# A change to a kernel

A Trainium2 kernel in Tile. Each change is traced through the code before it is run; then its result is given, and at the end why.

## The inputs

From the reference program:

~~~python
D_MODEL = 1024
BATCH = 1
SEQ = 512
DEPTH = 4
GRID_W = 64
CTX_LEN = 256
N_MIXERS = 3
EPS = 1e-6
GLA_HEADS = 4
GLA_DK = D_MODEL // 2
GLA_DV = D_MODEL
GLA_HK = GLA_DK // GLA_HEADS
GLA_HV = GLA_DV // GLA_HEADS
GLA_GATE_RANK = 16
GLA_TAU = 16.0
GLA_CHUNK = 64
ATT_HEAD_DIM = 64
ATT_Q_HEADS = D_MODEL // ATT_HEAD_DIM
ATT_KV_HEADS = 4
ATT_GROUP = ATT_Q_HEADS // ATT_KV_HEADS
ATT_Q_WIDTH = ATT_Q_HEADS * ATT_HEAD_DIM
ATT_KV_WIDTH = ATT_KV_HEADS * ATT_HEAD_DIM
ATT_SCALE = ATT_HEAD_DIM ** -0.5
WINDOW = 128
ATT_BLOCK = 128
ROPE_PAIRS = ATT_HEAD_DIM // 4
ROPE_BASE = 10000.0
RNN_WIDTH = 1280
RNN_HEADS = 10
RNN_HD = RNN_WIDTH // RNN_HEADS
CONV_W = 4
CONV_LEFT = 2
LRU_C = 8.0
kernel_name = 'hybrid_gla_swa_rglru_prefix_dit'
_drawn_inputs = setup_inputs
def setup_inputs(seed: int = 0) -> dict:
    key = jax.random.key(seed)
    keys = iter(jax.random.split(key, 32))
    def normal(shape, scale):
        return jax.random.normal(next(keys), shape, jnp.float32) * scale
    d = D_MODEL
    n_a = len(range(0, DEPTH, N_MIXERS))
    n_b = len(range(1, DEPTH, N_MIXERS))
    n_c = len(range(2, DEPTH, N_MIXERS))
    a_pow_c = jax.random.uniform(next(keys), (n_c, 2, RNN_WIDTH), jnp.float32, 0.9, 0.999)
    s = a_pow_c ** (1.0 / LRU_C)
    c_lam = jnp.log(s) - jnp.log1p(-s)
    return {
        'x': normal((BATCH, SEQ, d), 1.0),
        'c': normal((BATCH, d), 1.0),
        'ctx': normal((BATCH, CTX_LEN, d), 1.0),
        'c_ctx': normal((d,), 1.0),
        'w_mod': normal((DEPTH, d, 3 * d), 0.5 * d ** -0.5),
        'b_mod': normal((DEPTH, 3 * d), 0.02),
        'g_pre': 1.0 + normal((DEPTH, d), 0.05),
        'g_post': 1.0 + normal((DEPTH, d), 0.05),
        'a_w_in': normal((n_a, d, 2 * GLA_DK + 2 * GLA_DV), d ** -0.5),
        'a_w_g1': normal((n_a, 2, d, GLA_GATE_RANK), d ** -0.5),
        'a_w_g2': normal((n_a, 2, GLA_GATE_RANK, GLA_DK), GLA_GATE_RANK ** -0.5),
        'a_b_g': normal((n_a, 2, GLA_DK), 0.1),
        'a_g_head': 1.0 + normal((n_a, GLA_HEADS, GLA_HV), 0.05),
        'a_w_out': normal((n_a, GLA_DV, d), GLA_DV ** -0.5),
        'b_w_in': normal((n_b, d, 2 * ATT_Q_WIDTH + 2 * ATT_KV_WIDTH), d ** -0.5),
        'b_sink': normal((n_b, ATT_Q_HEADS), 0.5),
        'b_w_out': normal((n_b, ATT_Q_WIDTH, d), ATT_Q_WIDTH ** -0.5),
        'c_w_in': normal((n_c, d, 2 * RNN_WIDTH), d ** -0.5),
        'c_conv_w': normal((n_c, CONV_W, RNN_WIDTH), CONV_W ** -0.5),
        'c_conv_b': normal((n_c, RNN_WIDTH), 0.02),
        'c_w_ra': normal((n_c, 2, RNN_HEADS, RNN_HD, RNN_HD), RNN_HD ** -0.5),
        'c_b_ra': normal((n_c, 2, RNN_WIDTH), 0.02),
        'c_w_ri': normal((n_c, 2, RNN_HEADS, RNN_HD, RNN_HD), RNN_HD ** -0.5),
        'c_b_ri': normal((n_c, 2, RNN_WIDTH), 0.02),
        'c_lam': c_lam,
        'c_w_out': normal((n_c, RNN_WIDTH, d), RNN_WIDTH ** -0.5),
    }
def setup_inputs(seed=0):
    import zlib
    import numpy as np
    out = dict(_drawn_inputs(seed))
    spreads = {}
    factors = {'a_b_g': 2.959, 'b_sink': 8.0, 'c_conv_b': 2.714, 'c_b_ra': 64.0, 'c_b_ri': 29.356}
    for name, (base, spread) in spreads.items():
        noise = np.random.default_rng([zlib.crc32(name.encode()), seed]).standard_normal(out[name].shape)
        drawn = base * np.exp(spread * noise) if base else spread * noise
        out[name] = jnp.asarray(drawn.astype(out[name].dtype))
    for name, factor in factors.items():
        out[name] = (out[name] * factor).astype(out[name].dtype)
    return out
~~~

## The kernel

This version passes the check below. Parts that the changes do not touch are left out, as marked.

~~~python
import math
from contextlib import ExitStack
import numpy as np
import concourse.bass as bass
import concourse.tile as tile
from concourse import mybir
from concourse.masks import make_identity
from concourse._compat import with_exitstack
F32 = mybir.dt.float32
F32R = mybir.dt.float32r
BF16 = mybir.dt.bfloat16
AF = mybir.ActivationFunctionType
ALU = mybir.AluOpType
AX = mybir.AxisListType
PSUM = bass.MemoryType.PSUM
DRAM = bass.MemoryType.DRAM
P = 128
D = 1024
KC = D // P
TL, TC = 512, 256
T = TL + TC
NLAT, NCTX = TL // P, TC // P
EPS = 1e-6
GRID_W = 64
NEG = -1e30
GH, GDK, GDV = 4, 128, 256
LEVELS = (1, 2, 4, 8, 16, 32, 64, 128)
AH, ADH, AKV = 16, 64, 4
RW, RB = 1280, 10
CTX0 = TL
C_LEV = 0
C_M16 = C_LEV + 5 * 32
C_SEL = C_M16 + 128
C_COS = C_SEL + 2
C_SIN = C_COS + TL
C_ROT = C_SIN + TL
C_BAND = C_ROT + 128
C_END = C_BAND + 256
def constants():
# ... lines 40 to 51 left out
    row = np.repeat(np.arange(rows, dtype=np.float32), GRID_W)
    col = np.tile(np.arange(GRID_W, dtype=np.float32), rows)
# ... lines 54 to 66 left out
def view(ap, off, dims):
    return bass.AP(tensor=ap.tensor, offset=ap.offset + off, ap=[list(ap.ap[0])] + [list(d) for d in dims])
@with_exitstack
def body(ctx: ExitStack, tc: tile.TileContext, I, out, layers=(0, 1, 2, 3), dump=None):
    nc = tc.nc
    V, S, G, PE = nc.vector, nc.scalar, nc.gpsimd, nc.tensor
    cp = ctx.enter_context(tc.tile_pool(name="cp", bufs=1))
    wp = ctx.enter_context(tc.tile_pool(name="wp", bufs=2))
    pj = ctx.enter_context(tc.tile_pool(name="pj", bufs=2, space=PSUM))
    mx = ctx.enter_context(tc.tile_pool(name="mx", bufs=2, space=PSUM))
    sc = ctx.enter_context(tc.tile_pool(name="sc", bufs=2, space=PSUM))
    dr = ctx.enter_context(tc.tile_pool(name="dr", bufs=1, space=DRAM))
    def pjt():
        return pj.tile([P, 512], F32, name="pjt", tag="pj")
    def mxt():
        return mx.tile([P, 512], F32, name="mxt", tag="mx")
    def sct():
        return sc.tile([P, 2, 512], F32, name="sct", tag="sc")
    ident = cp.tile([P, P], F32, name="ident")
    make_identity(nc, ident)
    msk = cp.tile([P, C_COS], F32, name="msk")
    nc.scalar.dma_start(msk, I["const"][:, :C_COS])
    sel = cp.tile([P, 2, P], F32, name="sel")
    V.tensor_copy(sel, msk[:, C_SEL : C_SEL + 2].unsqueeze(2).to_broadcast([P, 2, P]))
    nhalf = cp.tile([P, 1], F32, name="nhalf")
    G.memset(nhalf, -0.5)
    ones1 = cp.tile([1, 32], F32, name="ones1")
    G.memset(ones1, 0.0)
    G.memset(ones1[:, 0:2], 1.0)
    with tc.tile_pool(name="small", bufs=1) as sp:
        r1 = sp.tile([64, P], F32, name="r1")
# ... lines 98 to 101 left out
        r2 = sp.tile([110, P], F32, name="r2")
        nc.scalar.dma_start(r2[0:40, :], I["c_conv_w"].rearrange("o j (b p) -> (o j b) p", p=P))
        nc.scalar.dma_start(r2[40:50, :], I["c_conv_b"].rearrange("o (b p) -> (o b) p", p=P))
        nc.scalar.dma_start(r2[50:70, :], I["c_b_ra"].rearrange("o d (b p) -> (o d b) p", p=P))
        nc.scalar.dma_start(r2[70:90, :], I["c_b_ri"].rearrange("o d (b p) -> (o d b) p", p=P))
        nc.scalar.dma_start(r2[90:110, :], I["c_lam"].rearrange("o d (b p) -> (o d b) p", p=P))
        ps = mxt()
        PE.transpose(ps[:, 0:64], r1, ident[:64, :64])
        PE.transpose(ps[:, 64:174], r2, ident[:110, :110])
        sm = cp.tile([P, 174], F32, name="sm")
        V.tensor_copy(sm, ps[:, 0:174])
    cw = sm[:, 64:104]
    cb = sm[:, 104:114]
    lam = sm[:, 154:174]
    hb = cp.tile([P, 40], F32, name="hb")
    V.tensor_scalar(hb, sm[:, 114:154], 0.5, None, op0=ALU.mult)
    cs = cp.tile([P, 16], F32, name="cs")
    S.activation(cs, sm[:, 0:16], AF.Tanh, scale=0.5)
    V.scalar_tensor_tensor(cs, cs, 1.0, sm[:, 0:16], op0=ALU.add, op1=ALU.mult)
    sT = cp.tile([P, KC, 32], F32, name="sT")
    G.memset(sT, 0.0)
    V.tensor_scalar(sT[:, :, 0:2], cs.rearrange("p (j k) -> p k j", j=2), 0.5, None, op0=ALU.mult)
    spt = cp.tile([P, 20], F32, name="spt")
    S.activation(spt, lam, AF.Abs)
    S.activation(spt, spt, AF.Exp, scale=-1.0)
    S.activation(spt, spt, AF.Ln, bias=1.0)
    spm = cp.tile([P, 20], F32, name="spm")
    V.tensor_scalar(spm, lam, 0.0, -1.0, op0=ALU.min, op1=ALU.mult)
    V.tensor_tensor(spt, spt, spm, op=ALU.add)
    sp4 = cp.tile([P, 20], F32, name="sp4")
    V.tensor_scalar(sp4, spt, -4.0, None, op0=ALU.mult)
    sp2 = cp.tile([P, 20], F32, name="sp2")
    V.tensor_scalar(sp2, spt, 2.0, None, op0=ALU.mult)
    Rh = cp.tile([P, KC, T], F32R, name="Rh")
    Rl = cp.tile([P, KC, T], F32R, name="Rl")
    OG = cp.tile([P, KC, T], F32, name="OG")
    gpt = cp.tile([P, 2, D], F32, name="gpt")
    cnt = [0]
    def raw():
        return wp.tile([P, 4, 256], F32, name="raw", tag="raw")
    def loadw(pieces, kc=KC):
        W = max(o + n for _, o, n in pieces)
        wh = wp.tile([P, KC, 256], F32R, name="wh", tag="wh")
        wl = wp.tile([P, KC, 256], F32R, name="wl", tag="wl")
        for k0 in range(0, kc, 4):
            kn = min(4, kc - k0)
            r = raw()
            for src, o, n in pieces:
                nc.sync.dma_start(
                    r[:, 0:kn, o : o + n],
                    src[k0 * P : (k0 + kn) * P, :].rearrange("(k p) n -> p k n", p=P),
                )
            split(wh[:, k0 : k0 + kn, :W], wl[:, k0 : k0 + kn, :W], r[:, 0:kn, :W])
        return wh, wl
    def split(h, l, x):
        S.copy(h, x)
        cnt[0] += 1
        e = G if cnt[0] % 3 == 0 else V
        e.tensor_tensor(l, x, h.bitcast(F32), op=ALU.subtract)
    def passes(ps, a, b, kc, rk):
        n = 0
        for k in range(kc):
            for u, v in ((0, 0), (0, 1), (1, 0)):
                PE.matmul(ps, a(u, k), b(v, k), start=(n == 0), stop=(n == 3 * kc - 1))
                n += 1
    STREAM = {"lat": (0, TL), "ctx": (CTX0, TC)}
    def ws(w, c0, stream):
        t0, n = STREAM[stream]
        R = (Rh, Rl)
        ps = pjt()
        passes(
            ps[:, :n],
            lambda u, k: w[u][:, k, c0 : c0 + P],
            lambda v, k: R[v][:, k, t0 : t0 + n],
            KC, None,
        )
        return ps[:, :n]
    def ts(wk, kc, rk, tts):
        ps = pjt()
        for n, tt in enumerate(tts):
            passes(
                ps[:, n * 256 : (n + 1) * 256],
                lambda u, k: rk(u, k)[:, tt * P : (tt + 1) * P],
                lambda v, k: wk(v, k),
                kc, None,
            )
        return ps.rearrange("p (c n) -> p c n", c=2)
    def tsw(w, tts):
        R = (Rh, Rl)
        return ts(lambda v, k: w[v][:, k, :], KC, lambda u, k: R[u][:, k, :], tts)
    AB = {}
    def mod_part(i, n, sink):
        r2 = []
        for half in range(2):
            r = raw()
            nc.sync.dma_start(
                r,
                I["w_mod"][i, half * 512 : (half + 1) * 512, n * 256 : (n + 1) * 256].rearrange(
                    "(k p) n -> p k n", p=P
                ),
            )
            r2.append(r)
        bm = wp.tile([1, 256], F32, name="bm", tag="bm", bufs=1)
        nc.sync.dma_start(bm, I["b_mod"][i : i + 1, n * 256 : (n + 1) * 256])
        ps = mxt()
        PE.matmul(ps[0:32, 0:256], ones1, bm, start=True, stop=False, skip_group_check=True)
        for k in range(KC):
            g = k % 4
            PE.matmul(
                ps[32 * g : 32 * g + 32, 0:256], sT[:, k, :], r2[k // 4][:, k % 4, :],
                start=(k < 4 and g != 0), stop=(k >= 4), skip_group_check=True,
            )
        sink(ps[:, 0:256])
    def mod_ss(i, n):
        if n == 0:
            AB[i] = cp.tile([P, 16, 2], F32, name="modT", tag="modT", bufs=2)
        mt = AB[i]
        def sink(ps):
            mp = wp.tile([P, 256], F32, name="mp", tag="mp")
            S.copy(mp, ps)
            pt = mxt()
            for c in range(2):
                PE.transpose(pt[:, c * P : (c + 1) * P], mp[:, c * P : (c + 1) * P], ident)
            V.tensor_reduce(
                mt[:, 2 * n : 2 * n + 2, :],
                pt[:, 0:256].rearrange("p (c g w) -> p c w g", c=2, g=4)[:, :, 0:2, :],
                axis=AX.X, op=ALU.add,
            )
            if n == 7:
                gpre = sm[:, 16 + 8 * i : 24 + 8 * i]
                for j in range(2):
                    V.scalar_tensor_tensor(
                        mt[:, 8:16, j], mt[:, 8:16, j], 1.0, gpre, op0=ALU.add, op1=ALU.mult
                    )
        mod_part(i, n, sink)
    def mod_gate(i, n):
        def sink(ps):
            gb = wp.tile([P, 256], F32, name="gb", tag="gb", bufs=1)
            nc.sync.dma_start(
                gb, I["g_post"][i : i + 1, n * 256 : (n + 1) * 256].to_broadcast([P, 256])
            )
            mp = wp.tile([P, 256], F32, name="mp", tag="mp")
            V.tensor_tensor(mp, ps, gb, op=ALU.mult)
            pt = mxt()
            for j in range(2):
                PE.matmul(pt[:, j * 256 : (j + 1) * 256], sel[:, j, :], mp, start=True, stop=True)
            S.copy(gpt[:, :, n * 256 : (n + 1) * 256], pt.rearrange("p (j n) -> p j n", j=2))
        mod_part(i, 8 + n, sink)
    pending = []
    def background(n):
        for _ in range(n):
            if pending:
                f, a = pending.pop(0)
                f(*a)
    def rstd_of(pool, ss, n, name):
        w = ss.shape[1]
        r = pool.tile([P, w], F32, name=name, tag=name, bufs=4)
        G.tensor_scalar(r, ss, 1.0 / n, EPS, op0=ALU.mult, op1=ALU.add)
        G.tensor_tensor(r, r, nhalf.to_broadcast([P, w]), op=ALU.pow)
        return r
    def pre_norm(pool, i, xs, xn_of):
        for j, (stream, tts) in enumerate((("ctx", (4, 5)), ("lat", (0, 1, 2, 3)))):
# ... lines 264 to 266 left out
            for tt in tts:
                xn[tt] = xn_of(tt)
                ss = pool.tile([P, 1], F32, name="ssx", tag="ssx", bufs=4)
# ... lines 270 to 272 left out
            for k in range(KC):
# ... lines 274 to 276 left out
                h = pool.tile([P, 512], F32, name="hT", tag="hT", bufs=2)
# ... lines 278 to 282 left out
                V.tensor_tensor(
                    Rl[:, k, t0 : t0 + n], h[:, :n], Rh[:, k, t0 : t0 + n].bitcast(F32), op=ALU.subtract
                )
    def finish(i, w_out, kc, extra, last, final, xsrc, xdst):
        tts_all = (0, 1, 2, 3) if last else (4, 5, 0, 1, 2, 3)
        pairs = ((0, 1), (2, 3)) if last else ((4, 5), (0, 1), (2, 3))
        nt = TL if last else T
        with tc.tile_pool(name=f"fin{i}", bufs=1, reuse_waits="tile") as fp:
            for k in range(KC):
                S.copy(Rh[:, k, :nt], OG[:, k, :nt])
                V.tensor_tensor(
                    Rl[:, k, :nt], OG[:, k, :nt], Rh[:, k, :nt].bitcast(F32), op=ALU.subtract
                )
            xs, y, ssq = {}, {}, {}
            for tt in tts_all:
                xs[tt] = fp.tile([P, D], F32, name=f"x{tt}")
                nc.scalar.dma_start(xs[tt], xsrc(tt))
                y[tt] = fp.tile([P, D], F32, name=f"y{tt}")
                ssq[tt] = fp.tile([P, 4], F32, name=f"ssq{tt}")
            for q in range(4):
                w = loadw([(w_out[0 : KC * P, q * 256 : (q + 1) * 256], 0, 256)])
                if kc > KC:
                    wx = loadw([(w_out[KC * P :, q * 256 : (q + 1) * 256], 0, 256)], kc - KC)
                R = (Rh, Rl)
                for pr in pairs:
                    ps = ts(
                        lambda v, k: w[v][:, k, :] if k < KC else wx[v][:, k - KC, :],
                        kc,
                        lambda u, k: R[u][:, k, :] if k < KC else extra[u][:, k - KC, :],
                        pr,
                    )
                    jj = 1 if pr[0] >= 4 else 0
                    for n, tt in enumerate(pr):
                        c = slice(q * 256, (q + 1) * 256)
                        S.activation(y[tt][:, c], ps[:, n, :], AF.Square, accum_out=ssq[tt][:, q : q + 1])
                        V.tensor_tensor(y[tt][:, c], ps[:, n, :], gpt[:, jj, c], op=ALU.mult)
                        if q == 3:
                            s1 = fp.tile([P, 1], F32, name="s1", tag="s1", bufs=4)
                            V.tensor_reduce(s1, ssq[tt], axis=AX.X, op=ALU.add)
                            r = rstd_of(fp, s1, D, "ry")
                            V.scalar_tensor_tensor(
                                xs[tt], y[tt], r, xs[tt], op0=ALU.mult, op1=ALU.add
                            )
                            nc.sync.dma_start(xdst(tt), xs[tt])
            if not final:
                pre_norm(fp, i + 1, xs, lambda tt: y[tt])
    def gla(i, a, ctx_out):
        w_in = I["a_w_in"][a]
        NLEV = [T // L for L in LEVELS]
        OFF = [2 * sum(NLEV[1:n]) for n in range(len(LEVELS))]
        TOT = 2 * T
        with tc.tile_pool(name=f"gla{i}", bufs=1, reuse_waits="tile") as mp:
            g2r = mp.tile([P, 2, 512], F32, name="g2r", tag="tmp")
# ... lines 336 to 341 left out
            g2 = mp.tile([P, 2, 512], F32R, name="g2")
# ... lines 343 to 353 left out
            w1h = wp.tile([P, KC, 256], F32R, name="wh", tag="wh")
            w1l = wp.tile([P, KC, 256], F32R, name="wl", tag="wl")
# ... lines 356 to 359 left out
            t1 = mp.tile([P, T], F32R, name="t1")
# ... lines 361 to 369 left out
            def gates(h):
                tmp = mp.tile([P, 2, T], F32, name="tmp", tag="tmp")
                ls = mp.tile([P, TOT], F32, name="ls", tag="ls")
                def lev(n):
                    if n == 0:
                        return tmp
                    return ls[:, OFF[n] : OFF[n] + 2 * NLEV[n]].rearrange("p (d n) -> p d n", d=2)
# ... lines 377 to 398 left out
                tl = mp.tile([P, 2, NLEV[-1]], F32, name="tl", tag="tl", bufs=2)
                V.tensor_copy(tl, lev(len(LEVELS) - 1))
                return (tmp, ls), tl
            def project(h):
                w = loadw([(w_in[:, h * P : (h + 1) * P], 0, P), (w_in[:, 512 + h * P : 640 + h * P], P, P)])
                q = mp.tile([P, T], F32, name="q", tag="q")
                Y = mp.tile([P, 2, T], F32, name="Y", tag="Y", bufs=2)
                for stream in ("ctx", "lat"):
                    t0, n = STREAM[stream]
                    if stream == "lat" or ctx_out:
                        ps = ws(w, 0, stream)
                        S.activation(q[:, t0 : t0 + n], ps, AF.Copy, scale=GDK ** -0.5)
                    ps = ws(w, P, stream)
                    S.copy(Y[:, :, t0 : t0 + n], ps.unsqueeze(1).to_broadcast([P, 2, n]))
                return q, Y
            def values(h):
                w = loadw([(w_in[:, 1024 + h * GDV : 1024 + (h + 1) * GDV], 0, GDV)])
                v = mp.tile([P, 6, GDV], F32, name="v", tag="v")
                for pr in ((4, 5), (0, 1), (2, 3)):
                    ps = tsw(w, pr)
                    S.copy(v[:, pr[0] : pr[0] + 2, :], ps)
                return v
            def levels(ls, q, Y):
                X = mp.tile([P, 2, T], F32, name="X", tag="X")
                A = mp.tile([P, 6, P], F32, name="A", tag="A")
# ... lines 424 to 433 left out
                for n, L in enumerate(LEVELS):
                    dims = ([2 * L, 16 // L], [T + L, 2], [1, L])
                    for gi, chunks in enumerate(groups if L < 128 else ()):
# ... lines 437 to 439 left out
                        if L == 1:
                            K = Y[:, 0, k0 : k0 + kn]
                        elif L <= 16:
                            K = mp.tile([P, 3 * P], F32, name="K", tag="K", bufs=2)
# ... lines 444 to 468 left out
                    if L < 128:
                        N = NLEV[n]
                        lf = ls[:, OFF[n] : OFF[n] + 2 * N] if n else l1.rearrange("p d n -> p (d n)")
                        def up(Z, nt, off, step):
                            m = nt // (2 * L)
                            z = view(Z, 0, ([2 * L, m], [T + L, 2], [1, L]))
                            t = view(lf, off, ([2, m], [step, 2], [0, L]))
                            V.tensor_tensor(z, z, t, op=ALU.mult)
                        up(Xf, nq, 1, N - 1)
                        up(Yf, T, N + 1, -N - 1)
                for gi, chunks in enumerate(groups):
# ... lines 480 to 487 left out
                    ml = mp.tile([P, 3, 160], F32, name="ml", tag="ml", bufs=2)
# ... lines 489 to 492 left out
                    dg = mp.tile([P, 3, 32], F32, name="dg", tag="dg", bufs=2)
# ... lines 494 to 502 left out
            def outputs(h, X, Y, A, v, tl):
                def ktr(c, pl):
                    ps = mxt()
                    PE.transpose(ps[:, 0:P], Y[:, pl, c * P : (c + 1) * P], ident)
                    k = mp.tile([P, P], F32, name="kt", tag="kt", bufs=3)
                    S.copy(k, ps[:, 0:P])
                    return k
                def step(s, c, pl):
                    k = ktr(c, pl)
                    ps = mxt()
                    PE.matmul(ps[:, 0:GDV], k, v[:, c, :], start=True, stop=True)
                    o = mp.tile([P, GDV], F32, name="st", tag="st", bufs=8)
                    if s is None:
                        S.copy(o, ps[:, 0:GDV])
                    else:
                        V.scalar_tensor_tensor(
                            o, s, tl[:, 1 - pl, c : c + 1], ps[:, 0:GDV], op0=ALU.mult, op1=ALU.add
                        )
                    return o
                gh = mp.tile([P, GDV], F32, name="gh", tag="gh")
# ... lines 523 to 531 left out
                for pr in ((4, 5), (0, 1), (2, 3)):
                    live = pr[0] < 4 or ctx_out
                    if live:
                        on = mp.tile([P, 2, GDV], F32, name="on", tag="on", bufs=2)
                    for n, c in enumerate(pr):
                        if live:
# ... lines 538 to 545 left out
                            ss = mp.tile([P, 1], F32, name="sso", tag="sso", bufs=4)
# ... lines 547 to 553 left out
                    if live:
                        ps = tsw(wz, pr)
                        th = mp.tile([P, 2, GDV], F32, name="th", tag="th", bufs=2)
# ... lines 557 to 571 left out
            for h in range(GH):
# ... lines 573 to 576 left out
                X, A = levels(ls, q, Y)
                v = values(h)
                prev = (h, X, Y, A, v, tl)
                background(3)
            outputs(*prev)
        finish_args[0] = (I["a_w_out"][a], KC, None)
    def attention(i):
        w_in = I["b_w_in"][0]
        with tc.tile_pool(name=f"att{i}", bufs=1, reuse_waits="tile") as mp:
            rope = mp.tile([P, 2, TL], F32, name="rope")
            nc.scalar.dma_start(rope, I["const"][:, C_COS : C_COS + 2 * TL].rearrange("p (c t) -> p c t", c=2))
            rb = mp.tile([P, 3 * P], F32, name="rb")
            nc.scalar.dma_start(rb, I["const"][:, C_ROT : C_ROT + 3 * P])
            rot = rb[:, 0:P]
            band = mp.tile([P, 2, P], BF16, name="band")
            V.tensor_copy(band, rb[:, P:].rearrange("p (c t) -> p c t", c=2))
            idb = mp.tile([P, P], BF16, name="idb")
            V.tensor_copy(idb, ident)
            snk = mp.tile([P, AH], F32, name="snk")
            nc.scalar.dma_start(snk, I["b_sink"].to_broadcast([P, AH]))
            def rotate(x):
                ps = mxt()
                PE.matmul(ps, rot, x[:, 0:TL], start=True, stop=True)
                a = mp.tile([P, TL], F32, name="ra", tag="ra", bufs=2)
                V.tensor_tensor(a, ps, rope[:, 1, :], op=ALU.mult)
                G.tensor_tensor(x[:, 0:TL], x[:, 0:TL], rope[:, 0, :], op=ALU.mult)
                V.tensor_tensor(x[:, 0:TL], x[:, 0:TL], a, op=ALU.add)
            wk = loadw([(w_in[:, 1024:1280], 0, 256)])
            kd = [mp.tile([P, T], F32, name=f"kd{g}") for g in range(AKV)]
            for b in range(2):
                kb = mp.tile([P, T], F32, name="kb", tag="kb", bufs=2)
# ... lines 608 to 615 left out
            v = mp.tile([P, 6, 256], F32, name="v")
            for pr in ((4, 5), (0, 1), (2, 3)):
                S.copy(v[:, pr[0] : pr[0] + 2, :], tsw(wv, pr))
            def project(b):
                w = loadw(
                    [(w_in[:, b * P : (b + 1) * P], 0, P), (w_in[:, 1536 + b * P : 1664 + b * P], P, P)]
                )
                q = mp.tile([P, T], F32, name="qa", tag="qa", bufs=2)
                g = mp.tile([P, T], F32, name="ga", tag="ga", bufs=2)
                for stream in ("ctx", "lat"):
                    t0, n = STREAM[stream]
                    S.copy(q[:, t0 : t0 + n], ws(w, 0, stream))
                rotate(q)
                for stream in ("ctx", "lat"):
                    t0, n = STREAM[stream]
                    ps = ws(w, P, stream)
                    S.activation(g[:, t0 : t0 + n], ps, AF.Tanh, scale=0.5)
                    V.scalar_tensor_tensor(
                        g[:, t0 : t0 + n], g[:, t0 : t0 + n], 1.0, ps, op0=ALU.add, op1=ALU.mult
                    )
                return q, g
            def attend(b, q, g):
                kv = b // 2
                for qt in (4, 5, 0, 1, 2, 3):
                    loc = [] if qt >= 4 else [t for t in (qt - 1, qt, qt + 1) if 0 <= t < NLAT]
                    nl = len(loc) * P
                    keys = loc + [4, 5]
                    n = len(keys) * P
                    order = [4, 5] + loc
                    pss = []
                    mxs = mp.tile([P, 2], F32, name="mxs", tag="mxs", bufs=3)
                    for e in range(2):
                        r = slice(64 * e, 64 * e + 64)
                        s = sct().rearrange("p c n -> p (c n)")
                        pss.append(s)
                        lq = q[r, qt * P : (qt + 1) * P]
                        PE.matmul(s[:, 0:TC], lq, kd[kv][r, CTX0:], start=True, stop=True, skip_group_check=True)
                        for m, t in enumerate(loc):
                            o = s[:, TC + m * P : TC + (m + 1) * P]
                            dif = t - qt
                            PE.matmul(
                                o, lq, kd[kv][r, t * P : (t + 1) * P], start=True, stop=(dif == 0),
                                skip_group_check=True,
                            )
                            if dif:
                                PE.matmul(
                                    o, idb, band[:, 0 if dif < 0 else 1, :], start=False, stop=True,
                                    skip_group_check=True,
                                )
                        V.tensor_reduce(mxs[:, e : e + 1], s[:, :n], axis=AX.X, op=ALU.max)
                    sk = snk[:, 2 * b : 2 * b + 2]
                    nm = mp.tile([P, 2, 2], F32, name="nm", tag="nm", bufs=3)
                    V.scalar_tensor_tensor(nm[:, 0, :], mxs, 0.125, sk, op0=ALU.mult, op1=ALU.max)
                    G.tensor_tensor(nm[:, 1, :], sk, nm[:, 0, :], op=ALU.subtract)
                    G.tensor_scalar(nm[:, 0, :], nm[:, 0, :], -1.0, None, op0=ALU.mult)
                    den = mp.tile([P, 2, 2], F32, name="den", tag="den", bufs=3)
                    S.activation(den[:, 1, :], nm[:, 1, :], AF.Exp)
                    po = mxt()
                    pts = []
                    pex = []
                    for e in range(2):
                        p = mp.tile([P, 640], F32, name="pe", tag="pe", bufs=3)
                        pex.append(p)
                        S.activation(
                            p[:, :n], pss[e][:, :n], AF.Exp, bias=nm[:, 0, e : e + 1], scale=0.125,
                            accum_out=den[:, 0, e : e + 1],
                        )
                    rd = mp.tile([P, 2], F32, name="rd", tag="rd", bufs=3)
                    V.tensor_tensor(rd, den[:, 0, :], den[:, 1, :], op=ALU.add)
                    V.reciprocal(rd, rd)
                    for e in range(2):
                        p = pex[e]
                        V.tensor_scalar(p[:, :n], p[:, :n], rd[:, e : e + 1], None, op0=ALU.mult)
                        pt = mp.tile([P, 640], F32, name="pt", tag="pt", bufs=3)
                        for m0 in range(0, len(order), 4):
                            m1 = min(m0 + 4, len(order))
                            ps = pjt()
                            for m in range(m0, m1):
                                PE.transpose(ps[:, (m - m0) * P : (m - m0 + 1) * P], p[:, m * P : (m + 1) * P], ident)
                            eng = V if (e + m0) % 2 else S
                            (S.copy if e else V.tensor_copy)(pt[:, m0 * P : m1 * P], ps[:, : (m1 - m0) * P])
                        pts.append(pt)
                    for e in range(2):
                        r = slice(64 * e, 64 * e + 64)
                        for m, t in enumerate(order):
                            PE.matmul(
                                po[r, 0:P], v[:, t, 64 * kv : 64 * kv + 64], pts[e][:, m * P : (m + 1) * P],
                                start=(m == 0), stop=(m == len(order) - 1), skip_group_check=True,
                            )
                    c = slice(qt * P, (qt + 1) * P)
                    V.scalar_tensor_tensor(OG[:, b, c], po[:, 0:P], 0.5, g[:, c], op0=ALU.mult, op1=ALU.mult)
            prev = None
            for b in range(KC):
                q, g = project(b)
                if prev is not None:
                    attend(*prev)
                prev = (b, q, g)
                background(2)
            attend(*prev)
        finish_args[0] = (I["b_w_out"][0], KC, None)
    def rglru(i, ex, mp):
        w_in = I["c_w_in"][0]
        TW = 776
        POS = {"lat": 2, "ctx": 518}
        def project(b):
            w = loadw([(w_in[:, b * P : (b + 1) * P], 0, P), (w_in[:, RW + b * P : RW + (b + 1) * P], P, P)])
            up = mp.tile([P, TW], F32, name="up", tag="up", bufs=2)
            for c in ((0, 2), (514, 518), (774, 776)):
                G.memset(up[:, c[0] : c[1]], 0.0)
            g = mp.tile([P, T], F32, name="gz", tag="gz", bufs=2)
            for stream in ("ctx", "lat"):
                t0, n = STREAM[stream]
                p0 = POS[stream]
                S.copy(up[:, p0 : p0 + n], ws(w, 0, stream))
            for stream in ("ctx", "lat"):
                t0, n = STREAM[stream]
                ps = ws(w, P, stream)
                S.activation(g[:, t0 : t0 + n], ps, AF.Tanh, scale=0.5)
                V.scalar_tensor_tensor(g[:, t0 : t0 + n], g[:, t0 : t0 + n], 1.0, ps, op0=ALU.add, op1=ALU.mult)
            return up, g
        def mix(b, up, g):
            u = mp.tile([P, TW], F32, name="u", tag="u", bufs=2)
# ... lines 738 to 745 left out
            uh = mp.tile([P, TW], F32R, name="uh", tag="uh")
            ul = mp.tile([P, TW], F32R, name="ul", tag="ul")
# ... lines 748 to 752 left out
            wgh = mp.tile([P, 4, P], F32R, name="wgh", tag="wgh", bufs=2)
            wgl = mp.tile([P, 4, P], F32R, name="wgl", tag="wgl", bufs=2)
            split(wgh, wgl, r[:, :, 0:P])
            gt = mp.tile([P, 4, T], F32, name="gt", tag="gt")
# ... lines 757 to 770 left out
            a = mp.tile([P, 2, T], F32, name="a", tag="a")
            th = mp.tile([P, 2, T], F32, name="th", tag="th")
# ... lines 773 to 806 left out
        prev = None
# ... lines 808 to 816 left out
    def tok(x0, c0):
        return lambda tt: (x0 if tt < 4 else c0)[(tt % 4) * P : (tt % 4 + 1) * P, :]
# ... lines 819 to 822 left out
    with tc.tile_pool(name="pre", bufs=1, reuse_waits="tile") as fp:
        xs, xn = {}, {}
        for tt in (4, 5, 0, 1, 2, 3):
            xs[tt] = fp.tile([P, D], F32, name=f"xp{tt}")
            nc.scalar.dma_start(xs[tt], xsrc(tt))
            xn[tt] = fp.tile([P, D], F32, name=f"xq{tt}")
        pre_norm(fp, first, xs, lambda tt: xn[tt])
    for i in layers:
# ... lines 831 to 837 left out
        xt = dr.tile([T, D], F32, name=f"xd{i}") if not final else None
# ... lines 839 to 847 left out
        if kind == 2:
            with tc.tile_pool(name=f"ex{i}", bufs=1, reuse_waits="tile") as xp:
                exh = xp.tile([P, RB - KC, T], F32R, name="exh")
                exl = xp.tile([P, RB - KC, T], F32R, name="exl")
                with tc.tile_pool(name=f"lru{i}", bufs=1, reuse_waits="tile") as mp:
# ... lines 853 to 859 left out
_INS = ['x', 'c', 'ctx', 'c_ctx', 'w_mod', 'b_mod', 'g_pre', 'g_post',
# ... lines 861 to 863 left out
def kernel(**inputs):
# ... lines 865 to 867 left out
    arrays, I = {}, {}
    for name in _INS + ["const"]:
        a = constants() if name == "const" else np.ascontiguousarray(inputs[name])
        arrays[f"in_{name}_dram"] = a
        I[name] = nc.dram_tensor(f"in_{name}_dram", a.shape, mybir.dt.from_np(a.dtype), kind="ExternalInput").ap()
    out = nc.dram_tensor("out_0_dram", (TL, D), F32, kind="ExternalOutput").ap()
# ... lines 874 to 878 left out
~~~

## The check

Each version is built for the chip and then run in the instruction-level simulator with its race detector on. The run must end, and the outputs must be finite and agree with the reference within bounds. A version can fail by a data race, a semaphore race, a deadlock, NaN or inf, wrong values, a read of memory that it has not written, or a refusal by the build. The simulator fills memory that was never written with NaN and refuses most reads of bytes that still belong to an earlier tile. Tile gives a tile its slot at its first write; tiles of one tag take their slots in the order in which the code first writes them, while other ready work may be reordered; a deadlock over slots is found when the kernel is built.

## Change 1, to the kernel above

~~~diff
--- before.py
+++ after.py
@@ -1,5 +1,5 @@
 import math
-from contextlib import ExitStack
+from contextlib import ExitStack, contextmanager
 import numpy as np
 import concourse.bass as bass
 import concourse.tile as tile
@@ -74,14 +74,20 @@
     wp = ctx.enter_context(tc.tile_pool(name="wp", bufs=2))
     pj = ctx.enter_context(tc.tile_pool(name="pj", bufs=2, space=PSUM))
     mx = ctx.enter_context(tc.tile_pool(name="mx", bufs=2, space=PSUM))
-    sc = ctx.enter_context(tc.tile_pool(name="sc", bufs=2, space=PSUM))
+    scp = [None]
     dr = ctx.enter_context(tc.tile_pool(name="dr", bufs=1, space=DRAM))
     def pjt():
         return pj.tile([P, 512], F32, name="pjt", tag="pj")
     def mxt():
         return mx.tile([P, 512], F32, name="mxt", tag="mx")
     def sct():
-        return sc.tile([P, 2, 512], F32, name="sct", tag="sc")
+        return scp[0].tile([P, 2, 512], F32, name="sct", tag="sc")
+    @contextmanager
+    def phase(name, bufs=2):
+        with tc.tile_pool(name=name, bufs=1, reuse_waits="tile") as sb:
+            with tc.tile_pool(name=name + "_ps", bufs=bufs, space=PSUM, reuse_waits="tile") as ps:
+                scp[0] = ps
+                yield sb
     ident = cp.tile([P, P], F32, name="ident")
     make_identity(nc, ident)
     msk = cp.tile([P, C_COS], F32, name="msk")
@@ -90,9 +96,6 @@
     V.tensor_copy(sel, msk[:, C_SEL : C_SEL + 2].unsqueeze(2).to_broadcast([P, 2, P]))
     nhalf = cp.tile([P, 1], F32, name="nhalf")
     G.memset(nhalf, -0.5)
-    ones1 = cp.tile([1, 32], F32, name="ones1")
-    G.memset(ones1, 0.0)
-    G.memset(ones1[:, 0:2], 1.0)
     with tc.tile_pool(name="small", bufs=1) as sp:
         r1 = sp.tile([64, P], F32, name="r1")
         nc.scalar.dma_start(r1[0:8, :], I["c"].rearrange("o (k p) -> (o k) p", p=P))
@@ -105,16 +108,20 @@
         nc.scalar.dma_start(r2[50:70, :], I["c_b_ra"].rearrange("o d (b p) -> (o d b) p", p=P))
         nc.scalar.dma_start(r2[70:90, :], I["c_b_ri"].rearrange("o d (b p) -> (o d b) p", p=P))
         nc.scalar.dma_start(r2[90:110, :], I["c_lam"].rearrange("o d (b p) -> (o d b) p", p=P))
+        r3 = sp.tile([96, P], F32, name="r3")
+        nc.scalar.dma_start(r3, I["b_mod"].rearrange("l (k p) -> (l k) p", p=P))
         ps = mxt()
         PE.transpose(ps[:, 0:64], r1, ident[:64, :64])
-        PE.transpose(ps[:, 64:174], r2, ident[:110, :110])
-        sm = cp.tile([P, 174], F32, name="sm")
-        V.tensor_copy(sm, ps[:, 0:174])
-    cw = sm[:, 64:104]
-    cb = sm[:, 104:114]
-    lam = sm[:, 154:174]
+        PE.transpose(ps[:, 64:160], r3, ident[:96, :96])
+        PE.transpose(ps[:, 160:270], r2, ident[:110, :110])
+        sm = cp.tile([P, 270], F32, name="sm")
+        V.tensor_copy(sm, ps[:, 0:270])
+    bmT = sm[:, 64:160]
+    cw = sm[:, 160:200]
+    cb = sm[:, 200:210]
+    lam = sm[:, 250:270]
     hb = cp.tile([P, 40], F32, name="hb")
-    V.tensor_scalar(hb, sm[:, 114:154], 0.5, None, op0=ALU.mult)
+    V.tensor_scalar(hb, sm[:, 210:250], 0.5, None, op0=ALU.mult)
     cs = cp.tile([P, 16], F32, name="cs")
     S.activation(cs, sm[:, 0:16], AF.Tanh, scale=0.5)
     V.scalar_tensor_tensor(cs, cs, 1.0, sm[:, 0:16], op0=ALU.add, op1=ALU.mult)
@@ -176,16 +183,17 @@
             KC, None,
         )
         return ps[:, :n]
-    def ts(wk, kc, rk, tts):
-        ps = pjt()
+    def ts(wk, kc, rk, tts, ps=None):
+        if ps is None:
+            ps = pjt().rearrange("p (c n) -> p c n", c=2)
         for n, tt in enumerate(tts):
             passes(
-                ps[:, n * 256 : (n + 1) * 256],
+                ps[:, n, :],
                 lambda u, k: rk(u, k)[:, tt * P : (tt + 1) * P],
                 lambda v, k: wk(v, k),
                 kc, None,
             )
-        return ps.rearrange("p (c n) -> p c n", c=2)
+        return ps
     def tsw(w, tts):
         R = (Rh, Rl)
         return ts(lambda v, k: w[v][:, k, :], KC, lambda u, k: R[u][:, k, :], tts)
@@ -201,15 +209,12 @@
                 ),
             )
             r2.append(r)
-        bm = wp.tile([1, 256], F32, name="bm", tag="bm", bufs=1)
-        nc.sync.dma_start(bm, I["b_mod"][i : i + 1, n * 256 : (n + 1) * 256])
         ps = mxt()
-        PE.matmul(ps[0:32, 0:256], ones1, bm, start=True, stop=False, skip_group_check=True)
         for k in range(KC):
             g = k % 4
             PE.matmul(
                 ps[32 * g : 32 * g + 32, 0:256], sT[:, k, :], r2[k // 4][:, k % 4, :],
-                start=(k < 4 and g != 0), stop=(k >= 4), skip_group_check=True,
+                start=(k < 4), stop=(k >= 4), skip_group_check=True,
             )
         sink(ps[:, 0:256])
     def mod_ss(i, n):
@@ -227,6 +232,11 @@
                 pt[:, 0:256].rearrange("p (c g w) -> p c w g", c=2, g=4)[:, :, 0:2, :],
                 axis=AX.X, op=ALU.add,
             )
+            bt = bmT[:, 24 * i + 2 * n : 24 * i + 2 * n + 2]
+            V.tensor_tensor(
+                mt[:, 2 * n : 2 * n + 2, :], mt[:, 2 * n : 2 * n + 2, :],
+                bt.unsqueeze(2).to_broadcast([P, 2, 2]), op=ALU.add,
+            )
             if n == 7:
                 gpre = sm[:, 16 + 8 * i : 24 + 8 * i]
                 for j in range(2):
@@ -240,12 +250,20 @@
             nc.sync.dma_start(
                 gb, I["g_post"][i : i + 1, n * 256 : (n + 1) * 256].to_broadcast([P, 256])
             )
+            bb = wp.tile([P, 256], F32, name="bb", tag="bb", bufs=1)
+            nc.sync.dma_start(
+                bb, I["b_mod"][i : i + 1, (8 + n) * 256 : (9 + n) * 256].to_broadcast([P, 256])
+            )
             mp = wp.tile([P, 256], F32, name="mp", tag="mp")
             V.tensor_tensor(mp, ps, gb, op=ALU.mult)
+            G.tensor_tensor(bb, bb, gb, op=ALU.mult)
             pt = mxt()
             for j in range(2):
                 PE.matmul(pt[:, j * 256 : (j + 1) * 256], sel[:, j, :], mp, start=True, stop=True)
-            S.copy(gpt[:, :, n * 256 : (n + 1) * 256], pt.rearrange("p (j n) -> p j n", j=2))
+            V.tensor_tensor(
+                gpt[:, :, n * 256 : (n + 1) * 256], pt.rearrange("p (j n) -> p j n", j=2),
+                bb.unsqueeze(1).to_broadcast([P, 2, 256]), op=ALU.add,
+            )
         mod_part(i, 8 + n, sink)
     pending = []
     def background(n):
@@ -287,7 +305,7 @@
         tts_all = (0, 1, 2, 3) if last else (4, 5, 0, 1, 2, 3)
         pairs = ((0, 1), (2, 3)) if last else ((4, 5), (0, 1), (2, 3))
         nt = TL if last else T
-        with tc.tile_pool(name=f"fin{i}", bufs=1, reuse_waits="tile") as fp:
+        with phase(f"fin{i}") as fp:
             for k in range(KC):
                 S.copy(Rh[:, k, :nt], OG[:, k, :nt])
                 V.tensor_tensor(
@@ -304,12 +322,13 @@
                 if kc > KC:
                     wx = loadw([(w_out[KC * P :, q * 256 : (q + 1) * 256], 0, 256)], kc - KC)
                 R = (Rh, Rl)
-                for pr in pairs:
+                for pi, pr in enumerate(pairs):
                     ps = ts(
                         lambda v, k: w[v][:, k, :] if k < KC else wx[v][:, k - KC, :],
                         kc,
                         lambda u, k: R[u][:, k, :] if k < KC else extra[u][:, k - KC, :],
                         pr,
+                        sct()[:, :, 0:256] if (q * len(pairs) + pi) % 2 else None,
                     )
                     jj = 1 if pr[0] >= 4 else 0
                     for n, tt in enumerate(pr):
@@ -331,7 +350,7 @@
         NLEV = [T // L for L in LEVELS]
         OFF = [2 * sum(NLEV[1:n]) for n in range(len(LEVELS))]
         TOT = 2 * T
-        with tc.tile_pool(name=f"gla{i}", bufs=1, reuse_waits="tile") as mp:
+        with phase(f"gla{i}") as mp:
             g2r = mp.tile([P, 2, 512], F32, name="g2r", tag="tmp")
             G.memset(g2r, 0.0)
             for d in range(2):
@@ -582,7 +601,7 @@
         finish_args[0] = (I["a_w_out"][a], KC, None)
     def attention(i):
         w_in = I["b_w_in"][0]
-        with tc.tile_pool(name=f"att{i}", bufs=1, reuse_waits="tile") as mp:
+        with phase(f"att{i}", 4) as mp:
             rope = mp.tile([P, 2, TL], F32, name="rope")
             nc.scalar.dma_start(rope, I["const"][:, C_COS : C_COS + 2 * TL].rearrange("p (c t) -> p c t", c=2))
             rb = mp.tile([P, 3 * P], F32, name="rb")
@@ -594,6 +613,8 @@
             V.tensor_copy(idb, ident)
             snk = mp.tile([P, AH], F32, name="snk")
             nc.scalar.dma_start(snk, I["b_sink"].to_broadcast([P, AH]))
+            def sbt():
+                return scp[0].tile([P, 512], F32, name="sbt", tag="sb")
             def rotate(x):
                 ps = mxt()
                 PE.matmul(ps, rot, x[:, 0:TL], start=True, stop=True)
@@ -620,8 +641,8 @@
                 w = loadw(
                     [(w_in[:, b * P : (b + 1) * P], 0, P), (w_in[:, 1536 + b * P : 1664 + b * P], P, P)]
                 )
-                q = mp.tile([P, T], F32, name="qa", tag="qa", bufs=2)
-                g = mp.tile([P, T], F32, name="ga", tag="ga", bufs=2)
+                q = mp.tile([P, T], F32, name="qa", tag="qa", bufs=3)
+                g = mp.tile([P, T], F32, name="ga", tag="ga", bufs=3)
                 for stream in ("ctx", "lat"):
                     t0, n = STREAM[stream]
                     S.copy(q[:, t0 : t0 + n], ws(w, 0, stream))
@@ -636,82 +657,109 @@
                 return q, g
             def attend(b, q, g):
                 kv = b // 2
-                for qt in (4, 5, 0, 1, 2, 3):
+                for qt in (4, 1, 5, 0, 2, 3):
                     loc = [] if qt >= 4 else [t for t in (qt - 1, qt, qt + 1) if 0 <= t < NLAT]
-                    nl = len(loc) * P
-                    keys = loc + [4, 5]
-                    n = len(keys) * P
                     order = [4, 5] + loc
-                    pss = []
-                    mxs = mp.tile([P, 2], F32, name="mxs", tag="mxs", bufs=3)
-                    for e in range(2):
+                    n4 = min(len(order), 4) * P
+                    five = len(order) == 5
+                    bank = [sbt() for _ in range(3 if five else 2)]
+                    def spot(m, e):
+                        return bank[e][:, m * P : (m + 1) * P] if m < 4 else bank[2][:, e * P : (e + 1) * P]
+                    def score(m, e):
                         r = slice(64 * e, 64 * e + 64)
-                        s = sct().rearrange("p c n -> p (c n)")
-                        pss.append(s)
                         lq = q[r, qt * P : (qt + 1) * P]
-                        PE.matmul(s[:, 0:TC], lq, kd[kv][r, CTX0:], start=True, stop=True, skip_group_check=True)
-                        for m, t in enumerate(loc):
-                            o = s[:, TC + m * P : TC + (m + 1) * P]
-                            dif = t - qt
+                        if m == 0:
                             PE.matmul(
-                                o, lq, kd[kv][r, t * P : (t + 1) * P], start=True, stop=(dif == 0),
+                                bank[e][:, 0:TC], lq, kd[kv][r, CTX0:], start=True, stop=True,
                                 skip_group_check=True,
                             )
-                            if dif:
-                                PE.matmul(
-                                    o, idb, band[:, 0 if dif < 0 else 1, :], start=False, stop=True,
-                                    skip_group_check=True,
-                                )
-                        V.tensor_reduce(mxs[:, e : e + 1], s[:, :n], axis=AX.X, op=ALU.max)
+                            return
+                        t = order[m]
+                        PE.matmul(
+                            spot(m, e), lq, kd[kv][r, t * P : (t + 1) * P], start=True, stop=(t == qt),
+                            skip_group_check=True,
+                        )
+                    def mask(m, e):
+                        dif = order[m] - qt
+                        if dif:
+                            PE.matmul(
+                                spot(m, e), idb, band[:, 0 if dif < 0 else 1, :], start=False, stop=True,
+                                skip_group_check=True,
+                            )
+                    for m in (0,) + tuple(range(2, len(order))):
+                        if m < 4:
+                            for e in range(2):
+                                score(m, e)
+                            if m:
+                                for e in range(2):
+                                    mask(m, e)
+                        else:
+                            for e in range(2):
+                                score(m, e)
+                                mask(m, e)
+                    mxs = mp.tile([P, 2, 2], F32, name="mxs", tag="mxs", bufs=3)
+                    for e in range(2):
+                        V.tensor_reduce(mxs[:, 0, e : e + 1], bank[e][:, :n4], axis=AX.X, op=ALU.max)
                     sk = snk[:, 2 * b : 2 * b + 2]
                     nm = mp.tile([P, 2, 2], F32, name="nm", tag="nm", bufs=3)
-                    V.scalar_tensor_tensor(nm[:, 0, :], mxs, 0.125, sk, op0=ALU.mult, op1=ALU.max)
-                    G.tensor_tensor(nm[:, 1, :], sk, nm[:, 0, :], op=ALU.subtract)
-                    G.tensor_scalar(nm[:, 0, :], nm[:, 0, :], -1.0, None, op0=ALU.mult)
-                    den = mp.tile([P, 2, 2], F32, name="den", tag="den", bufs=3)
-                    S.activation(den[:, 1, :], nm[:, 1, :], AF.Exp)
-                    po = mxt()
-                    pts = []
+                    if five:
+                        V.tensor_reduce(
+                            mxs[:, 1, :], bank[2][:, 0:256].rearrange("p (e t) -> p e t", e=2),
+                            axis=AX.X, op=ALU.max,
+                        )
+                        V.tensor_tensor(mxs[:, 0, :], mxs[:, 0, :], mxs[:, 1, :], op=ALU.max)
+                    V.scalar_tensor_tensor(nm[:, 0, :], mxs[:, 0, :], 0.125, sk, op0=ALU.mult, op1=ALU.max)
+                    V.tensor_tensor(nm[:, 1, :], sk, nm[:, 0, :], op=ALU.subtract)
+                    V.tensor_scalar(nm[:, 0, :], nm[:, 0, :], -1.0, None, op0=ALU.mult)
+                    den = mp.tile([P, 2, 3], F32, name="den", tag="den", bufs=3)
                     pex = []
                     for e in range(2):
-                        p = mp.tile([P, 640], F32, name="pe", tag="pe", bufs=3)
+                        p = mp.tile([P, 640], F32, name="pe", tag="pe", bufs=4)
                         pex.append(p)
+                        bias = nm[:, 0, e : e + 1]
                         S.activation(
-                            p[:, :n], pss[e][:, :n], AF.Exp, bias=nm[:, 0, e : e + 1], scale=0.125,
-                            accum_out=den[:, 0, e : e + 1],
+                            p[:, :n4], bank[e][:, :n4], AF.Exp, bias=bias, scale=0.125,
+                            accum_out=den[:, e, 0:1],
                         )
+                        if five:
+                            S.activation(
+                                p[:, 512:640], spot(4, e), AF.Exp, bias=bias, scale=0.125,
+                                accum_out=den[:, e, 2:3],
+                            )
+                    S.activation(den[:, :, 1], nm[:, 1, :], AF.Exp)
                     rd = mp.tile([P, 2], F32, name="rd", tag="rd", bufs=3)
-                    V.tensor_tensor(rd, den[:, 0, :], den[:, 1, :], op=ALU.add)
+                    V.tensor_reduce(rd, den[:, :, 0 : 3 if five else 2], axis=AX.X, op=ALU.add)
                     V.reciprocal(rd, rd)
+                    pts = []
                     for e in range(2):
                         p = pex[e]
-                        V.tensor_scalar(p[:, :n], p[:, :n], rd[:, e : e + 1], None, op0=ALU.mult)
-                        pt = mp.tile([P, 640], F32, name="pt", tag="pt", bufs=3)
-                        for m0 in range(0, len(order), 4):
-                            m1 = min(m0 + 4, len(order))
-                            ps = pjt()
-                            for m in range(m0, m1):
-                                PE.transpose(ps[:, (m - m0) * P : (m - m0 + 1) * P], p[:, m * P : (m + 1) * P], ident)
-                            eng = V if (e + m0) % 2 else S
-                            (S.copy if e else V.tensor_copy)(pt[:, m0 * P : m1 * P], ps[:, : (m1 - m0) * P])
+                        V.tensor_scalar(
+                            p[:, : len(order) * P], p[:, : len(order) * P], rd[:, e : e + 1], None, op0=ALU.mult
+                        )
+                        for m in range(len(order)):
+                            PE.transpose(spot(m, e), p[:, m * P : (m + 1) * P], ident)
+                        pt = mp.tile([P, 512], F32, name="pt", tag="pt", bufs=4)
+                        (V.tensor_copy if e else S.copy)(pt[:, :n4], bank[e][:, :n4])
                         pts.append(pt)
-                    for e in range(2):
-                        r = slice(64 * e, 64 * e + 64)
-                        for m, t in enumerate(order):
+                    if five:
+                        p5 = mp.tile([P, 256], F32, name="p5", tag="p5", bufs=2)
+                        V.tensor_copy(p5, bank[2][:, 0:256])
+                    po = mxt()
+                    for m, t in enumerate(order):
+                        for e in range(2):
+                            x = pts[e][:, m * P : (m + 1) * P] if m < 4 else p5[:, e * P : (e + 1) * P]
                             PE.matmul(
-                                po[r, 0:P], v[:, t, 64 * kv : 64 * kv + 64], pts[e][:, m * P : (m + 1) * P],
+                                po[64 * e : 64 * e + 64, 0:P], v[:, t, 64 * kv : 64 * kv + 64], x,
                                 start=(m == 0), stop=(m == len(order) - 1), skip_group_check=True,
                             )
                     c = slice(qt * P, (qt + 1) * P)
                     V.scalar_tensor_tensor(OG[:, b, c], po[:, 0:P], 0.5, g[:, c], op0=ALU.mult, op1=ALU.mult)
-            prev = None
+            todo = [(b,) + project(b) for b in range(2)]
             for b in range(KC):
-                q, g = project(b)
-                if prev is not None:
-                    attend(*prev)
-                prev = (b, q, g)
+                attend(*todo.pop(0))
+                if b + 2 < KC:
+                    todo.append((b + 2,) + project(b + 2))
                 background(2)
-            attend(*prev)
         finish_args[0] = (I["b_w_out"][0], KC, None)
     def rglru(i, ex, mp):
         w_in = I["c_w_in"][0]
@@ -849,7 +897,7 @@
             with tc.tile_pool(name=f"ex{i}", bufs=1, reuse_waits="tile") as xp:
                 exh = xp.tile([P, RB - KC, T], F32R, name="exh")
                 exl = xp.tile([P, RB - KC, T], F32R, name="exl")
-                with tc.tile_pool(name=f"lru{i}", bufs=1, reuse_waits="tile") as mp:
+                with phase(f"lru{i}") as mp:
                     rglru(i, (exh, exl), mp)
                 background(99)
                 finish(i, *finish_args[0], last, final, xsrc, xdst)
~~~

### Trace

1. The hunks, in order.
- Import of `contextmanager`.
- Global PSUM pool `sc` removed; `phase` opens an SBUF pool and a PSUM pool per phase; `sct()` draws tag "sc" from `scp[0]`.
- `ones1` removed.
- `r3` [96,128] loads `b_mod`; `sm` grows to 270 columns; `bmT`, `cw`, `cb`, `lam`, `hb` re-offset.
- `ts` takes an optional `ps`.
- `mod_part`: bias matmul removed, `start=(k < 4)`.
- `mod_ss`: adds `bt` into `mt`.
- `mod_gate`: new `bb`, GpSimd multiply, VectorE add into `gpt`.
- `finish`: `phase`, alternate outputs in `sct()[:, :, 0:256]`.
- `gla` and `lru` use `phase`; attention uses `phase(..., 4)` and tag "sb" [P,512].
- "qa", "ga" go to 3 slots.
- `attend` rewritten: `bank`, `spot`, `mxs` [P,2,2], `den` [P,2,3], "pe" 4 slots, "pt" [P,512] 4 slots, `p5`.
- The driver loop projects two blocks ahead.

2. PSUM banks. `pj` 2 + `mx` 2 are global. Tag "sc" is 2 banks × 2 slots = 4; tag "sb" is 1 bank × 4 = 4. Each phase totals 8 of 8. Whether the left-out lines of attention, `pre_norm`, `levels` or `mix` call `sct()` is not visible, and the "pre" pool is not turned into a phase.

3. Offsets in `sm`. `r1` fills 0:64, `r3` 64:160, `r2` 160:270, within 512 columns. `r2` rows 0:40 map to 160:200 (`cw`), 40:50 to 200:210 (`cb`), 50:90 to 210:250 (`hb`), 90:110 to 250:270 (`lam`). `b_mod` is 4 × 3072 = 4 × 24 rows of 128 = 96 rows, so column `24*i + k`. All offsets agree.

4. `mod_part`. k = 0..3 start in quadrants 0..3, and k = 4..7 accumulate on the same quadrants. The Trainium skill (PSUM — Partial Sum Buffer) states that a first matmul clears bits over its bank and only the quadrants it writes. The four groups stay independent.

5. Bias. In `mod_ss`, chunk n covers column blocks 2n and 2n+1, and `bt` is `bmT[:, 24*i+2n : 24*i+2n+2]`; n = 7, i = 3 gives 86:88. The add precedes the `n == 7` scaling. In `mod_gate` the old value was the quadrant sum of (W part + bias) × `gb`; the new is the sum of W part × `gb` plus `bb × gb`. Columns (8+n)·256 reach 3072 at n = 3. GpSimd touches only SBUF tiles `bb`, `gb`; the VectorE add has one PSUM input. The arithmetic matches.

6. `finish`. With 3 pairs, index q·3+pi alternates `pjt` and `sct`. In the `sct` view, n = 0 and n = 1 land in separate banks, 256 columns each, each group with its own start. Readers use `ps[:, n, :]`, which has the same shape in both forms.

7. Slots of "sb". Order qt = 4, 1, 5, 0, 2, 3 needs 2, 3, 2, 2, 3, 2 banks (qt 0: order [4,5,0,1]; qt 3: [4,5,2,3]). No tile needs more than 3 of 4 slots, and release of a query tile's banks depends only on its own reads and copies. "qa"/"ga": project(0), project(1) take two slots; project(b+2) follows attend(b), so at most three are live. "pe", "pt" hold 2 of 4, `p5` 1 of 2. No slot cycle forms.

8. Accumulation in `bank[0]`, `bank[1]`. For qt = 1, order is [4,5,0,1,2]. m = 0 writes 0:256. m = 2: score into `bank[0]` 256:384, score into `bank[1]`, then a mask into each; the second score starts in another bank, so the first's bits survive. m = 3 is t == qt, no mask. m = 4: score e=0, mask e=0, score e=1, mask e=1, so each mask directly follows its own start in program order. The values add correctly in that order.

9. Are TensorE row tiles kept apart by bank? `lq = q[r, ...]` and `kd[kv][r, ...]` start at partition 0 for e = 0 and at 64 for e = 1, K = 64: two different row tiles. The old code gave each e its own `sct()` tile. For m < 4 the new code keeps that with `bank[e]`. For m = 4, `spot` returns `bank[2][:, e * P : (e + 1) * P]`, so both row tiles write one tile and one bank, on all 128 output partitions. The Trainium skill (PSUM — Partial Sum Buffer) states that different row tiles may not access the same bank at once, that software must synchronise them, and that two such writes within one tiling mode raise the collision error.

10. What orders those two writes? The sequence on TensorE for qt = 1 is: score (rows 0:64, columns 0:128), mask (rows 0:128, columns 0:128), score (rows 64:128, columns 128:256), mask. Tile gives two TensorE instructions queue order only, with no semaphore, and that order does not suffice across row tiles; separate PSUM tiles are the guard, and that guard is gone here. The two scores touch disjoint columns. The K = 128 mask sits between them. The Trainium skill (TensorE: Matmul & The Clock Gate) gives in-order start and end of matmuls, and overlap for distinct row groups; it does not say that a full-array matmul in between acts as a completion barrier. The score-then-mask pair was already present in the old code, but two half-array tiles in one bank were not. No printed line waits for the e = 0 score to finish before the e = 1 score. First occurrence: layer 1, b = 0, qt = 1.

11. Softmax. `mxs[:, 1, :]` is written and read only when `five`. `den[:, e, 0]`, `den[:, :, 1]` are always written, `den[:, e, 2]` only when `five`, and the reduce reads 0:3 or 0:2 accordingly. `p` is written on `:n4` plus 512:640 when five; the scale reads `len(order)*P` = 256, 512 or 640 columns, all written. ScalarE and VectorE accesses to one bank tile are serialised by Tile.

12. Transposes into `spot(m, e)` use K = 128, overwrite after the Exp reads (same tile, cross-engine wait), and cover `:n4` and `bank[2][:, 0:256]` fully before the copies. In `po`, e = 0 writes quadrants 0–1, e = 1 quadrants 2–3; interleaved starts clear separate quadrants, and column tiles may share a bank. Sound.

13. SBUF. Attention gains "qa" +3072, "ga" +3072, "pe" +2560, "pt" 8192 − 7680 = +512, `p5` +2048 bytes; `wp` swaps `bm` for `bb` at equal size; `sm` +384. The full total cannot be formed with lines left out; the attention pool's printed tiles come to roughly 75 KiB.

14. Weighing. Offsets, bias algebra, start flags, slots and written ranges all close. The open fault is steps 9–10: row tiles 0 and 64 writing `bank[2]` with only queue order between them. It arises on every five-key query tile, and the intervening mask is the only thing that could separate them. The forecast is a PSUM bank conflict, reported as a data race, at qt = 1 of the first attention block; a pass follows only if that mask counts as ordering.

Verdict before the run: it fails with a data race (chance of passing: 42 in 100).

### Result

The version failed with a data race.

~~~text
PsumBankConflict: PSUM bank conflict (core 0): PE WRITE(sbt_5889) and the earlier PE WRITE(sbt_5889) both use PSUM bank 4, partitions 0-31, and nothing orders them: the earlier instruction is PE instruction #3907 and engine PE is only synchronized with PE instructions through #3903. PSUM collision: two Tensor Engine matmuls from different row tiles (stationary operands at SBUF partitions 0 and 64, tiling mode 64x128) write the same PSUM bank quadrant (partitions 0-127 and 0-127) without ordering. The PE array runs different row tiles of one tiling mode concurrently; on trn2 this is NRT error 1004 (PSUM_COLLISION) at 4 or more fp32 columns per matmul and silently wrong sums at 1-2 columns.
Prior Instruction I-5898 :  PE Matmult out=[dt.float32@sbt_5889_set:[[512, 128], [1, 128]]] in=[dt.float32@kd0_5308_set+256:[[768, 64], [1, 128]], dt.float32@qa_5611_set+128:[[768, 64], [1, 128]]] start_tensor_calc=True stop_tensor_calc=False tile_size=(64, 128) tile_position=(0, 0) 
Current Instruction I-5900 :  PE Matmult out=[dt.float32@sbt_5889_set+128:[[512, 128], [1, 128]]] in=[dt.float32@kd0_5308_set+49408:[[768, 64], [1, 128]], dt.float32@qa_5611_set+49280:[[768, 64], [1, 128]]] start_tensor_calc=True stop_tensor_calc=False tile_size=(64, 128) tile_position=(64, 0) 
~~~

## Trying a fix

Steps 9 and 10 found it: tile sbt_5889 is bank[2] at qt = 1. Instruction #3907, I-5898, is the e = 0 score at tile position (0, 0). I-5900 is the e = 1 score at (64, 0), columns from 128. Separate banks remove the shared one.

~~~diff
--- before.py
+++ after.py
@@ -663,7 +663,7 @@
                     n4 = min(len(order), 4) * P
                     five = len(order) == 5
-                    bank = [sbt() for _ in range(3 if five else 2)]
+                    bank = [sbt() for _ in range(4 if five else 2)]
                     def spot(m, e):
-                        return bank[e][:, m * P : (m + 1) * P] if m < 4 else bank[2][:, e * P : (e + 1) * P]
+                        return bank[e][:, m * P : (m + 1) * P] if m < 4 else bank[2 + e][:, 0:P]
                     def score(m, e):
                         r = slice(64 * e, 64 * e + 64)
@@ -704,8 +704,6 @@
                     nm = mp.tile([P, 2, 2], F32, name="nm", tag="nm", bufs=3)
                     if five:
-                        V.tensor_reduce(
-                            mxs[:, 1, :], bank[2][:, 0:256].rearrange("p (e t) -> p e t", e=2),
-                            axis=AX.X, op=ALU.max,
-                        )
+                        for e in range(2):
+                            V.tensor_reduce(mxs[:, 1, e : e + 1], spot(4, e), axis=AX.X, op=ALU.max)
                         V.tensor_tensor(mxs[:, 0, :], mxs[:, 0, :], mxs[:, 1, :], op=ALU.max)
                     V.scalar_tensor_tensor(nm[:, 0, :], mxs[:, 0, :], 0.125, sk, op0=ALU.mult, op1=ALU.max)
@@ -744,5 +742,6 @@
                     if five:
                         p5 = mp.tile([P, 256], F32, name="p5", tag="p5", bufs=2)
-                        V.tensor_copy(p5, bank[2][:, 0:256])
+                        for e in range(2):
+                            V.tensor_copy(p5[:, e * P : (e + 1) * P], spot(4, e))
                     po = mxt()
                     for m, t in enumerate(order):
~~~

Each bank of a query tile now takes scores from one row tile only; the maximum, Exp, transpose and copy follow spot. A five-key tile holds 4 of the 4 "sb" slots, so it waits for its predecessor's copies. Those copies need no later "sb" tile, and first writes follow order 0, 1, 2, 3, so no slot cycle appears. PSUM stays at 8 banks. Later code that the stopped run never reached is the main risk. Chance of passing: 87 in 100.

The patched version passed the check.

The run confirms that this version passes; it was not run on a chip. The patch cures the fault: the two score row tiles of a query tile no longer write one PSUM tile. A later query tile may take the same bank, but only after the last use of the tile that held it. The split maximum and `p5` copy are untested alone. Given up is one free "sb" slot: a five-key tile held 3 of 4, so a neighbour could draw one bank early. `bank[2]` was the only PSUM tile in the printed lines that both row tiles wrote.

## Why change 1 failed

The rule comes from the PSUM page cited in step 9 and from the message: different row tiles of one tiling mode may not write one bank quadrant at once, and software must order them. Before the change a separate `sct()` tile for each `e` protected these scores. On a chip such a collision gives error 1004 at 4 or more columns; whether the mask between the two scores would keep them apart there was not run.

The trace in hindsight. Steps 9 and 10 decided it. The result settles step 14's doubt for the simulator: the mask does not order the scores.

Step 7 holds for the failing version. In the patched version its counts become 2, 4, 2, 2, 4, 2, and the build found no deadlock over slots.

Step 2 (`sct()` calls, the "pre" pool) and step 13 (SBUF total) rested on left-out lines; the build accepted both, and the patch adds no `sct()` call and no SBUF tile. No second fault was named.

To carry over. When matmuls whose operands start at different partitions (here 0 and 64, K = 64) are repacked into shared PSUM tiles, check that no two row tiles of one tiling mode write the same bank quadrant unless a wait or an explicit drain orders the writes; a separate PSUM tile for each row tile is the simple way under Tile. Disjoint columns and TensorE queue order do not separate them.
